# A change to a kernel

A Trainium2 kernel in Tile. Each change is traced through the code before it is run; then its result is given, and at the end why.

## The inputs

From the reference program:

~~~python
D_MODEL = 1024
BATCH = 1
SEQ = 256
DEPTH = 1
N_MEM = 256
HEAD_DIM = 64
FOX_HEADS = D_MODEL // HEAD_DIM
FOX_W = FOX_HEADS * HEAD_DIM
SB_HEADS = D_MODEL // HEAD_DIM
SB_W = SB_HEADS * HEAD_DIM
LRU_W = D_MODEL
LRU_BLOCKS = D_MODEL // HEAD_DIM
LRU_BW = LRU_W // LRU_BLOCKS
LRU_CONV = 4
LRU_C = 8.0
MEM_HEADS = 4
MEM_HD = D_MODEL // MEM_HEADS
MEM_W = MEM_HEADS * MEM_HD
N_BRANCH = 4
BRANCH_W = D_MODEL
D_FF = ((8 * D_MODEL // 3 + 255) // 256) * 256
FFN_CONV = 3
Q_BLOCK = 128
EPS = 1e-6
N_IN = 3 * FOX_W + FOX_HEADS + 2 * LRU_W + 3 * SB_W + MEM_W + N_BRANCH * D_MODEL
DEPTH_2 = 2
GRID_W = 64
CTX_LEN = 256
N_HEADS = 8
N_KV_HEADS = 2
HEAD_DIM_2 = 128
Q_PER_KV = N_HEADS // N_KV_HEADS
ROPE_THETA = 10000.0
GLA_HEADS = 4
GLA_DK = D_MODEL // 2 // GLA_HEADS
GLA_DV = D_MODEL // GLA_HEADS
GLA_RANK = 16
GLA_TAU = 16.0
GLA_CHUNK = 64
CONV_CH = D_MODEL
CONV_WIDTH = 31
D_FF_2 = -(-8 * D_MODEL // (3 * 256)) * 256
ALPHA = (2.0 * DEPTH_2) ** 0.25
def setup_inputs(seed=0):
    out = dict(first_inputs(seed))
    for name, value in second_inputs(seed + 1).items():
        if name != "x":
            out[name + "_2"] = value
    return out
def setup_inputs(seed=0):
    import zlib
    import numpy as np
    out = dict(_drawn_inputs(seed))
    spreads = {}
    factors = {'attn_norm_g': 6.676,
     'mem_norm_g': 8.0,
     'fox_q_norm_g': 8.0,
     'fox_k_norm_g': 8.0,
     'lru_conv_b': 5.65,
     'lru_b_a': 8.0,
     'lru_b_x': 8.0,
     'mem_q_norm_g': 8.0,
     'mem_k_norm_g': 8.0,
     'b_gate': 8.0,
     'ffn_norm_g': 4.93,
     'ffn_conv_b': 8.0,
     'ctx_2': 8.0,
     'c_ctx_2': 8.0,
     'b_ada_2': 6.706,
     'q_norm_2': 8.0,
     'k_norm_2': 8.0,
     'w_att_o_2': 7.4,
     'gla_w_a2_2': 8.0,
     'gla_b_a_2': 8.0,
     'gla_norm_2': 8.0,
     'conv_b_dw_2': 8.0,
     'conv_ln_g_2': 8.0,
     'conv_ln_b_2': 8.0}
    for name, (base, spread) in spreads.items():
        noise = np.random.default_rng([zlib.crc32(name.encode()), seed]).standard_normal(out[name].shape)
        drawn = base * np.exp(spread * noise) if base else spread * noise
        out[name] = jnp.asarray(drawn.astype(out[name].dtype))
    for name, factor in factors.items():
        out[name] = (out[name] * factor).astype(out[name].dtype)
    return out
~~~

## The kernel

This version passes the check below. Parts that the changes do not touch are left out, as marked.

~~~python
import math
from contextlib import ExitStack, contextmanager
import numpy as np
import concourse.bass as bass
import concourse.tile as tile
from concourse import mybir
F32 = mybir.dt.float32
F32R = mybir.dt.float32r
I32 = mybir.dt.int32
U8 = mybir.dt.uint8
AF = mybir.ActivationFunctionType
ALU = mybir.AluOpType
AX = mybir.AxisListType
P = 128
D = 1024
T = 256
KT = 8
FT = 22
EPS = 1e-6
ALPHA = 4.0 ** 0.25
# ... lines 21 to 33 left out
HALVES = ((6, 5), (6, 5))
WHOLE = ((8, 8, 6),)
# ... lines 36 to 48 left out
    for name, _, n in p:
# ... lines 50 to 71 left out
def _consts():
# ... lines 73 to 93 left out
    co, si = np.cos(ang).T, np.sin(ang).T
# ... lines 95 to 99 left out
        same = (i[:, None] // (2 * s)) == (i[None] // (2 * s))
# ... lines 101 to 103 left out
def _pack(x):
    ws = np.zeros((NUNITS, P, 1024), np.float32)
    def f(m):
        return m.reshape(KT, P, m.shape[1] // P, P).transpose(2, 1, 0, 3)
# ... lines 108 to 145 left out
    for l in range(2):
# ... lines 147 to 161 left out
        glu = col("glu")
# ... lines 163 to 213 left out
    w2 = np.zeros((2, 33, 2, 512), np.float32)
# ... lines 215 to 217 left out
        w2[l, 32] = x["gla_b_a_2"][l]
    def fm(a):
        return a.reshape(T, KT, P).transpose(2, 1, 0)
    tok = np.stack([fm(x["x"][0]), fm(x["mem"][0]), fm(x["ctx_2"][0])])
# ... lines 222 to 224 left out
class Builder:
    def __init__(self, tc, a, ctx):
        self.tc, self.nc, self.a, self.ctx = tc, tc.nc, a, ctx
        self.n_lo = 0
        ep = lambda **k: ctx.enter_context(tc.tile_pool(**k))
        self.cp = ep(name="cp", bufs=1)
        self.wp = ep(name="wp", bufs=3)
        self.mmp = ep(name="mmp", bufs=4, space=bass.MemoryType.PSUM)
        self.atp = ep(name="atp", bufs=3, space=bass.MemoryType.PSUM)
        self.stp = ep(name="stp", bufs=1, space=bass.MemoryType.PSUM)
    def act(self, out, in_, f=AF.Copy, **k):
        return self.nc.scalar.activation(out, in_, f, **k)
    def tt(self, out, a, b, op, eng=None):
        return (eng or self.nc.vector).tensor_tensor(out=out, in0=a, in1=b, op=op)
    def stt(self, out, a, s, b, op0, op1):
        return self.nc.vector.scalar_tensor_tensor(out=out, in0=a, scalar=s, in1=b, op0=op0, op1=op1)
    def ts(self, out, a, s1, s2, op0, op1=None, eng=None):
        kw = {} if op1 is None else {"op1": op1}
        return (eng or self.nc.vector).tensor_scalar(out=out, in0=a, scalar1=s1, scalar2=s2, op0=op0, **kw)
    def mm(self, out, l, r, start=True, stop=True, **k):
        return self.nc.tensor.matmul(out, lhsT=l, rhs=r, start=start, stop=stop, **k)
# ... lines 246 to 248 left out
    def pvc(self, n, i=0):
        o = PV[n][0] + i
        return self.pv[:, o:o + 1]
    def pvs(self, n):
        return self.pv[:, slice(*PV[n])]
    def cst(self, n):
        return self.cc[:, slice(*CC[n])]
    @contextmanager
    def pool(self, name, side=None):
        kw = {} if side is None else {"side": side}
        with self.tc.tile_pool(name=name, bufs=1, reuse_waits="tile", **kw) as p:
            yield p
    @contextmanager
    def phase(self, name, t1=6, t2=6, t4=0):
        old = getattr(self, "tmp", None)
        with self.pool(name) as p:
            self.tmp = (p, {"t1": t1, "t2": t2, "t4": t4})
            yield p
        self.tmp = old
    def t(self, name, w=T, rows=P):
        p, bufs = self.tmp
        tag = "t1" if w <= T else "t2" if w <= 512 else "t4"
        return p.tile([rows, w], F32, tag=tag, name=name, bufs=bufs[tag])
# ... lines 272 to 274 left out
        return self.atp.tile([P, 512], F32, tag="at", name=name)
    def st(self):
        return self.stp.tile([P, 512], F32, tag="st", name="st")
    def split(self, src, hi, lo, eng=None):
        self.act(hi, src)
        self.tt(lo, src, hi.bitcast(F32), ALU.subtract, eng or self.lo_eng())
    def psplit(self, ps, hi, lo):
        self.act(hi, ps)
        self.tt(lo, ps, hi.bitcast(F32), ALU.subtract)
    def unit(self, idx, n=1024):
        raw = self.wp.tile([P, 1024], F32, tag="raw", name="raw", bufs=3)
        self.nc.sync.dma_start(raw[:, :n], self.a["ws"][idx, :, :n])
        hi = self.wp.tile([P, 1024], F32R, tag="whi", name="whi", bufs=3)
# ... lines 288 to 290 left out
    def mm3(self, o, w, x, nk, xk, first=True, last=True):
# ... lines 292 to 300 left out
    def proj(self, name, n, h, N, evac, u0=0):
        g = 512 // N
        hh, hl = h
        for i in range(0, n, g):
            ps = self.mmp.tile([P, 512], F32, tag="mm", name="mm")
            m = min(g, n - i)
            for j in range(m):
                w = self.unit(POS[name] + u0 + i + j)
                self.mm3(ps[:, j * N:(j + 1) * N], w, (lambda k: hh[:, k], lambda k: hl[:, k]), KT, 0)
            evac(ps[:, :m * N], i)
    def proj_pair(self, name, ft, ha, hb, N):
        out = []
        ps = None
        for j, (hh, hl) in enumerate((ha, hb)):
            if N == 512 or j == 0:
                ps = self.mmp.tile([P, 512], F32, tag="mm", name="mm")
            o = ps[:, :N] if N == 512 else ps[:, j * N:(j + 1) * N]
            w = self.unit(POS[name] + 2 * ft + j)
            self.mm3(o, w, (lambda k, hh=hh: hh[:, k], lambda k, hl=hl: hl[:, k]), KT, 0)
            out.append(o)
        return out
    def proj_tok(self, name, cols, h, N, evac):
        hh, hl = h
        for c in range(cols // T):
            w = [self.unit(POS[name] + 2 * c + j) for j in range(2)]
            for t0 in range(0, N // P, 2):
                ps = self.mmp.tile([P, 512], F32, tag="mm", name="mm")
                for t in range(2):
                    o = ps[:, t * T:(t + 1) * T]
                    tok = slice((t0 + t) * P, (t0 + t + 1) * P)
                    n = 0
                    for x, part in ((hh, 0), (hl, 0), (hh, 1)):
                        for k in range(KT):
                            wk = w[k // 4][part][:, (k % 4) * T:(k % 4 + 1) * T]
                            self.mm(o, x[:, k, tok], wk, start=n == 0, stop=n == 23)
                            n += 1
                evac(ps, t0, c * T)
    def rsqrt(self, ps, w):
        v, r, t = self.t("nv", w), self.t("nr", w), self.t("nt", w)
        self.ts(v, ps, EPS, None, ALU.add)
        self.ts(r.bitcast(I32), v.bitcast(I32), -0.5, float(0x5F377000), ALU.mult, ALU.add)
        for c in (1.5009, 1.5000006):
            self.tt(t, r, r, ALU.mult)
            self.stt(t, t, -0.5, v, ALU.mult, ALU.mult)
            self.stt(r, t, c, r, ALU.add, ALU.mult)
        return r
    def mean(self, x):
        s = self.t("fsum")
        self.nc.vector.tensor_reduce(out=s, in_=x.rearrange("p f n -> p n f"), axis=AX.X, op=ALU.add)
# ... lines 350 to 382 stand in the diff
        prs = []
        for qt in range(2):
            ps = self.ps("lg")
            o = 0
            for seg in segs:
                n = seg[0].shape[-1]
                for c, (qc, kc) in enumerate(zip(q, seg)):
                    self.mm(ps[:, o:o + n], qc[:, qt * P:(qt + 1) * P], kc, start=c == 0, stop=c == len(q) - 1)
                o += n
            nm, sm, rs = self.col("nm"), self.col("sm"), self.col("rs")
            self.nc.vector.tensor_reduce(out=nm, in_=ps[:, :nk], axis=AX.X, op=ALU.max, negate=True)
            pr = self.t("pr", 512)
            self.act(pr[:, :nk], ps[:, :nk], AF.Exp, bias=nm, accum_out=sm)
            self.nc.vector.reciprocal(rs, sm)
            self.ts(pr[:, :nk], pr[:, :nk], rs, None, ALU.mult)
            prs.append(pr)
        pts = []
        for i in range(0, nkt, 2):
            ps = self.ps("pt")
            for kt in range(i, i + 2):
                for qt in range(2):
                    o = (kt - i) * T + qt * P
                    self.nc.tensor.transpose(ps[:, o:o + P], prs[qt][:, kt * P:(kt + 1) * P], self.cst("ident"))
            pt = self.t("ptsb", 512)
            (self.act if i == 0 else self.nc.vector.tensor_copy)(pt, ps)
            pts.append(pt)
        ov = self.ps("av")
        for d in range(nd):
            for kt in range(nkt):
                self.mm(ov[:, d * T:(d + 1) * T], vt(kt, d), pts[kt // 2][:, kt % 2 * T:kt % 2 * T + T], start=kt == 0,
                        stop=kt == nkt - 1)
        evac(ov)
    def block1(self, xt):
# ... lines 416 to 422 stand in the diff
            self.wl = bp.tile([P, 2, KT, P], F32, tag="wl", name="wl")
            nc.scalar.dma_start(self.wl, self.a["wl"])
            wr = self.t("wfr", P)
# ... lines 426 to 432 stand in the diff
            self.branch(1, h, y, acc, True)
            y = self.fox(h, s8, ybuf, bp)
            self.branch(0, h, y, acc, False)
            y = self.stick(h, s8, ybuf)
            self.branch(2, h, y, acc, False)
# ... lines 438 to 444 stand in the diff
            self.proj_tok("memv", D, mh, T, lambda ps, t0, c0: self.act(
                mv[:, :, c0:c0 + T], ps.rearrange("p (t c) -> p t c", t=2)))
            mq = s8("mq")
            self.proj("memq", 8, h, T, lambda ps, f: self.mem_norm(ps, mq[:, f:f + 2], self.mqg))
            y = ybuf("ymem")
            for hd in range(4):
                a, b = 2 * hd, 2 * hd + 1
                self.attend([mq[:, a], mq[:, b]], [[mk[:, a], mk[:, b]]], T,
                            lambda kt, d, hd=hd: mv[:, kt, hd * T + d * P:hd * T + (d + 1) * P], 2,
                            lambda ov, a=a, b=b: self.psplit(ov.rearrange("p (d n) -> p d n", d=2), y[0][:, a:b + 1],
                                                             y[1][:, a:b + 1]))
            self.branch(3, h, y, acc, False)
            mx = ybuf("mx")
            for f in range(KT):
                self.act(mx[0][:, f], acc[:, f], scale=0.5)
                self.stt(mx[1][:, f], acc[:, f], 0.5, mx[0][:, f].bitcast(F32), ALU.mult, ALU.subtract)
            self.proj("out", 8, mx, T, self.residual(xt))
# ... lines 462 to 469 stand in the diff
                self.act(gp[:, 2:], pg)
                c = self.t("cv")
                w = lambda i: self.pvc("fcw", i * FT + ft)
                self.ts(c, gp[:, 0:T], w(0), self.pvc("fcb", ft), ALU.mult, ALU.add)
                self.stt(c, gp[:, 1:1 + T], w(1), c, ALU.mult, ALU.add)
                self.stt(c, gp[:, 2:2 + T], w(2), c, ALU.mult, ALU.add)
                self.act(c, c, AF.Silu)
                return c
            res = self.residual(xt)
            self.ffn("gu", "dn", (hh, hl), T, WHOLE, hidden, lambda ps, f, si: res(ps, f), bp)
    def residual(self, xt):
        def f(ps, ft):
            self.tt(xt[:, ft:ft + 2], ps.rearrange("p (f n) -> p f n", n=T), xt[:, ft:ft + 2], ALU.add)
        return f
    def branch(self, n, h, y, acc, first):
        for ft in range(KT):
            pg, py = self.proj_pair(f"gb{n}", ft, h, y, T)
            t = self.t("gt")
            self.act(t, pg, AF.Tanh, bias=self.hbg[:, n * 8 + ft:n * 8 + ft + 1], scale=0.5)
# ... lines 489 to 493 left out
    def mem_norm(self, ps, out, g):
        raw, sq = self.t("hraw", 512), self.t("hsq", 512)
        self.act(raw, ps)
        self.act(sq, ps, AF.Square)
        st = self.st()
# ... lines 499 to 503 left out
    def lru(self, h, s8, ybuf, bp):
        nc = self.nc
        xc, ga = s8("xc"), s8("ga")
# ... lines 507 to 546 left out
    def fox(self, h, s8, ybuf, bp):
        nc = self.nc
        ps = self.st()
# ... lines 550 to 565 left out
        def ev(dst, g):
            def f(ps, ft):
                raw, sq = self.t("hraw", 512), self.t("hsq", 512)
                self.act(raw, ps)
                self.act(sq, ps, AF.Square)
                st = self.st()
                self.mm(st, self.cst("b64"), sq)
                r = self.rsqrt(st, 512)
                for half in range(2):
                    self.stt(dst[half][:, ft:ft + 2].rearrange("p f n -> p (f n)"), raw, g[:, half:half + 1], r,
                             ALU.mult, ALU.mult)
            return f
# ... lines 578 to 587 left out
        cm = self.cst("cmask")
        rows = ((0, P), (P, 384))
        for ft in range(KT):
# ... lines 591 to 617 left out
        self.act(out, out, AF.Exp, scale=-1.0)
        self.act(out, out, AF.Ln, bias=1.0)
    def av_pair(self, y, ft, v, pts):
        ov = self.ps("av")
        for kt in range(2):
# ... lines 623 to 645 left out
        for ft in range(KT):
# ... lines 647 to 667 left out
    def ffn(self, gu, dn, h, N, sets, hidden, down, bp):
        hb = 13 if N == 512 else 22
        base = POS[dn]
        ft = 0
        for si, chunks in enumerate(sets):
            nk = sum(chunks)
            hid = []
            for _ in range(nk):
                pg, pu = self.proj_pair(gu, ft, h, h, N)
# ... lines 677 to 685 left out
                ps = self.mmp.tile([P, 512], F32, tag="mm", name="mm")
# ... lines 687 to 695 left out
    def ada(self, l):
        nc = self.nc
        out = [self.cp.tile([P, 48], F32, tag=f"ada{l}{v}", name=f"ada{l}{v}") for v in range(2)]
        with self.phase(f"ada{l}", t1=2, t2=0):
            for g in range(6):
                ps = self.ps("ad")
                for k in range(KT):
                    raw = self.wp.tile([P, 1024], F32, tag="raw", name="wada", bufs=3)
# ... lines 704 to 712 left out
                for v in range(2):
                    src = pt[:, :T].rearrange("p (b j c) -> p j b c", b=2, j=4)[:, :, :, v]
                    o = PV[f"bada{l}"][0] + g * 8
                    self.tt(out[v][:, g * 8:(g + 1) * 8].rearrange("p (j b) -> p j b", b=2), src,
                            self.pv[:, o:o + 8].rearrange("p (j b) -> p j b", b=2), ALU.add)
                    if g in (1, 4):
                        c = out[v][:, g * 8:(g + 1) * 8]
                        self.ts(c, c, 1.0, None, ALU.add)
        return out
    def qk_norm(self, ps, w, out, g):
        raw, sq = self.t("hraw", 512)[:, :w], self.t("hsq", 512)[:, :w]
        self.act(raw, ps)
        self.act(sq, ps, AF.Square)
        st = self.st()[:, :w]
        self.mm(st, self.cst("i128"), sq)
        r = self.rsqrt(st, w)
        self.stt(out, raw, g, r, ALU.mult, ALU.mult)
    def rope(self, t):
        for i in range(0, t.shape[1], 2):
            x = t[:, i:i + 2]
            sw = self.t("rsw", 512).rearrange("p (f n) -> p f n", n=T)
            self.act(sw[:64], x[64:])
            self.act(sw[64:], x[:64])
            bc = lambda n_: self.cst(n_).unsqueeze(1).to_broadcast([P, 2, T])
# ... lines 737 to 786 stand in the diff
            for i in range(2):
                o, a = cum[:, d, i], e[:, i * T:(i + 1) * T]
                if d:
                    o, a = o[:, ::-1], a[:, ::-1]
# ... lines 791 to 797 stand in the diff
        q2 = self.t("q2", 512).rearrange("p (h n) -> p h n", h=2)
        self.ts(q2, qkp[:, :, 0], 2.0, None, ALU.mult)
        for li, sz in enumerate(LEVELS):
            nb = T // (2 * sz)
            F = self.t("gF", 1024).rearrange("p (h w n) -> p h w n", h=2, w=2)
            for i in range(2):
                v = lambda t: t.rearrange("p (b two s) -> p b two s", two=2, s=sz)
                B, C, FQ, FK = v(cum[:, 0, i]), v(cum[:, 1, i]), v(F[:, i, 0]), v(F[:, i, 1])
                sh = [P, nb, sz]
                br = B[:, :, 0, sz - 1:sz].to_broadcast(sh)
                cr = C[:, :, 1, 0:1].to_broadcast(sh)
                self.tt(FQ[:, :, 1], B[:, :, 1], br, ALU.subtract)
                self.tt(FQ[:, :, 0], C[:, :, 0], cr, ALU.subtract)
                self.tt(FK[:, :, 0], br, B[:, :, 0], ALU.subtract, nc.gpsimd)
                self.tt(FK[:, :, 1], cr, C[:, :, 1], ALU.subtract, nc.gpsimd)
            self.act(F, F, AF.Exp, scale=1.0 / 16.0)
            self.tt(F, F, qkp, ALU.mult)
# ... lines 815 to 821 left out
            elif sz == 64:
                self.act(am[:, :, 0::3], ps)
            else:
                nc.vector.copy_predicated(out=am[:, :, 0::3], mask=self.gmask(li), data=ps)
        ps = self.ps("ga").rearrange("p (h b n) -> p h b n", h=2, n=P)
        for i in range(2):
            for t in range(2):
                self.mm(ps[:, i, t], qkp[:, i, 1, t * P:(t + 1) * P], q2[:, i, t * P:(t + 1) * P])
        nc.vector.copy_predicated(out=am[:, :, 0::3], mask=self.gmask(0), data=ps)
        if S is not None:
            qb = self.t("qb", 1024).rearrange("p (d h n) -> p d h n", d=2, h=2)
            self.act(qb, cum, AF.Exp, scale=1.0 / 16.0)
            for d in range(2):
                self.tt(qb[:, d], qb[:, d], qkp[:, :, 0], ALU.mult)
        st = self.st()
        for i in range(2):
            hd = 2 * hp + i
            ov = self.ps("ov")
            for dv in range(2):
# ... lines 841 to 847 stand in the diff
                        self.mm(o, S[:, d, hd, dv * P:(dv + 1) * P], qb[:, d, i], start=False, stop=d == 1)
            sq = self.t("hsq", 512)
            self.act(sq, ov, AF.Square)
            self.act(qkp[:, i].rearrange("p d n -> p (d n)"), ov)
            for dv in range(2):
                self.mm(st[:, i * T:(i + 1) * T], self.cst("i256"), sq[:, dv * T:(dv + 1) * T], start=dv == 0,
                        stop=dv == 1)
        r = self.rsqrt(st, 512).rearrange("p (h n) -> p h n", h=2)
        for dv in range(2):
            o = qkp[:, :, dv]
# ... lines 858 to 864 stand in the diff
            self.tt(w[:, d], cum[:, d, :, e].to_broadcast([P, 2, T]), cum[:, d], ALU.subtract)
        self.act(w, w, AF.Exp, scale=1.0 / 16.0)
        for d in range(2):
            self.tt(w[:, d], w[:, d], qk[:, 2 * hp:2 * hp + 2, 1], ALU.mult)
        for i in range(2):
            hd = 2 * hp + i
            pt = self.ps("gt")
            for d in range(2):
                for jt in range(2):
                    c = (2 * d + jt) * P
                    nc.tensor.transpose(pt[:, c:c + P], w[:, d, i, jt * P:(jt + 1) * P], self.cst("ident"))
            kt = self.t("gkt", 512)
            self.act(kt, pt)
            ps = self.ps("gs").rearrange("p (d n) -> p d n", d=2)
# ... lines 879 to 1046 stand in the diff
        self.pv = cp.tile([P, NPV], F32, tag="pv", name="pv")
        nc.scalar.dma_start(self.pv, self.a["pv"])
        nc.scalar.dma_start(self.cc, self.a["cst"])
        self.gm = cp.tile([P, len(LEVELS), P], U8, tag="gm", name="gm")
# ... lines 1051 to 1056 left out
        for t, n in ((self.hbg, "bgate"), (self.hba, "lba"), (self.hbx, "lbx")):
            self.ts(t, self.pvs(n), 0.5, None, ALU.mult)
        self.spl, e = c("spl", 8), c("spe", 8)
        self.softplus_abs(e, self.pvs("lam"))
        self.ts(self.spl, self.pvs("lam"), 0.0, None, ALU.min)
        self.tt(self.spl, e, self.spl, ALU.subtract)
        self.ts(self.spl, self.spl, 4.0, None, ALU.mult)
        self.fqg = c("fqgs", 2)
        self.ts(self.fqg, self.pvs("fqg"), 0.125, None, ALU.mult)
        self.mqg = c("mqgs", 2)
        self.ts(self.mqg, self.pvs("mqg"), 1.0 / 16.0, None, ALU.mult)
        self.qns = c("qns", 2)
        for l in range(2):
            self.ts(self.qns[:, l:l + 1], self.pvc(f"qn{l}"), P ** -0.5, None, ALU.mult)
# ... lines 1071 to 1073 left out
        nc.gpsimd.memset(self.hm[64:, 1:2], 0.125)
        self.dwh = [c(f"dwh{l}", 248) for l in range(2)]
        for l in range(2):
            self.ts(self.dwh[l], self.pvs(f"dw{l}"), 0.5, None, ALU.mult)
# ... lines 1078 to 1088 stand in the diff
    def __getitem__(self, i):
        return self.t[i[1]]
def build(tc, a, out, stage="all"):
    nc = tc.nc
# ... lines 1093 to 1098 stand in the diff
        nc.sync.dma_start(xt, a["tok"][0])
        b.setup()
        if stage in ("all", "b1"):
            b.block1(xt)
        if stage == "b1":
            nc.sync.dma_start(out, xt)
# ... lines 1105 to 1137 stand in the diff
    import concourse.bacc as _bacc
    from concourse.bass_utils import run_bass_kernel_spmd as _run
    arrays = _pack({k: np.asarray(v) for k, v in inputs.items()})
    nc = _bacc.Bacc("TRN2", target_bir_lowering=False, num_devices=1)
    a = {k: nc.dram_tensor(f"in_{k}", v.shape, mybir.dt.from_np(v.dtype), kind="ExternalInput").ap()
# ... lines 1143 to 1148 left out
    return np.ascontiguousarray(got.transpose(2, 1, 0).reshape(1, T, D))
~~~

## The check

Each version is built for the chip and then run in the instruction-level simulator with its race detector on. The run must end, and the outputs must be finite and agree with the reference within bounds. A version can fail by a data race, a semaphore race, a deadlock, NaN or inf, wrong values, a read of memory that it has not written, or a refusal by the build. The simulator fills memory that was never written with NaN and refuses most reads of bytes that still belong to an earlier tile. Tile gives a tile its slot at its first write; tiles of one tag take their slots in the order in which the code first writes them, while other ready work may be reordered; a deadlock over slots is found when the kernel is built.

## Change 1, to the kernel above

~~~diff
--- before.py
+++ after.py
@@ -350,33 +350,35 @@
         ps = self.st()[:, :T]
         self.mm(ps, self.cst("i1024"), s)
         return ps
-    def mean_sq(self, x, p):
-        sq = p.tile([P, KT, T], F32, tag="sq", name="sq")
-        self.act(sq, x, AF.Square)
-        return self.mean(sq)
-    def rms_h(self, x, g, hh, hl, p):
-        r = self.rsqrt(self.mean_sq(x, p), T)
+    def mean_sq(self, x):
+        ps = self.st()[:, :T]
+        for f in range(KT):
+            sq = self.t("sq")
+            self.act(sq, x[:, f], AF.Square)
+            self.mm(ps, self.cst("i1024"), sq, start=f == 0, stop=f == KT - 1)
+        return ps
+    def rms_h(self, x, g, hh, hl):
+        r = self.rsqrt(self.mean_sq(x), T)
         for f in range(KT):
             t = self.t("ht")
             self.stt(t, x[:, f], self.pvc(g, f), r, ALU.mult, ALU.mult)
             self.split(t, hh[:, f], hl[:, f])
-    def ln_core(self, x, p, inplace=False):
+    def ln_core(self, x, xc):
         m = self.mean(x)
-        xc = x if inplace else p.tile([P, KT, T], F32, tag="xc", name="xc")
         self.tt(xc, x, m.unsqueeze(1).to_broadcast([P, KT, T]), ALU.subtract)
-        return xc, self.rsqrt(self.mean_sq(xc, p), T)
-    def modulate(self, x, sc, sh, hh, hl, p):
-        xc, r = self.ln_core(x, p)
+        return self.rsqrt(self.mean_sq(xc), T)
+    def modulate(self, x, xc, sc, sh, hh, hl):
+        r = self.ln_core(x, xc)
         for f in range(KT):
             t = self.t("ht")
             self.stt(t, xc[:, f], sc[:, f:f + 1], r, ALU.mult, ALU.mult)
             self.act(hh[:, f], t, AF.Identity, bias=sh[:, f:f + 1])
             self.stt(hl[:, f], t, sh[:, f:f + 1], hh[:, f].bitcast(F32), ALU.add, ALU.subtract)
-    def post(self, z, g, b, p):
-        xc, r = self.ln_core(z, p, True)
+    def post(self, z, g, b):
+        r = self.ln_core(z, z)
         for f in range(KT):
             t = self.t("ht")
-            self.stt(t, xc[:, f], self.pvc(g, f), r, ALU.mult, ALU.mult)
+            self.stt(t, z[:, f], self.pvc(g, f), r, ALU.mult, ALU.mult)
             self.act(z[:, f], t, AF.Identity, bias=self.pvc(b, f))
     def attend(self, q, segs, nk, vt, nd, evac):
         nkt = nk // P
@@ -416,7 +418,6 @@
         nc = self.nc
         with self.pool("b1") as bp, self.phase("b1t", t1=6, t2=8) as tp:
             s8 = lambda n: bp.tile([P, KT, T], F32, tag="s8", name=n, bufs=7)
-            big = SlotPool(s8)
             hh = bp.tile([P, KT, T], F32R, tag="hh", name="hh")
             hl = bp.tile([P, KT, T], F32R, tag="hl", name="hl")
             ybuf = lambda n: tuple(bp.tile([P, KT, T], F32R, tag="y" + q, name=n + q, bufs=2) for q in "hl")
@@ -426,7 +427,7 @@
             nc.scalar.dma_start(wr, self.a["wff"].rearrange("p k c -> p (k c)"))
             self.wff = [bp.tile([P, P], F32R, tag=f"wff{q}", name=f"wff{q}") for q in "hl"]
             self.split(wr, *self.wff, eng=nc.vector)
-            self.rms_h(xt, "attn_g", hh, hl, big)
+            self.rms_h(xt, "attn_g", hh, hl)
             h = (hh, hl)
             y = self.lru(h, s8, ybuf, bp)
             acc = bp.tile([P, KT, T], F32, tag="acc", name="acc")
@@ -438,7 +439,7 @@
             memt = s8("memt")
             nc.sync.dma_start(memt, self.a["tok"][1])
             mh = ybuf("mh")
-            self.rms_h(memt, "mem_g", *mh, big)
+            self.rms_h(memt, "mem_g", *mh)
             mk = s8("mk")
             self.proj("memk", 8, mh, T, lambda ps, f: self.mem_norm(ps, mk[:, f:f + 2], self.pvs("mkg")))
             mv = s8("mv").rearrange("p f n -> p (f n)").rearrange("p (t c) -> p t c", t=2)
@@ -462,8 +463,7 @@
         with self.pool("b1f") as bp, self.phase("b1ft", t1=10, t2=2) as tp:
             hh = bp.tile([P, KT, T], F32R, tag="hh", name="hh")
             hl = bp.tile([P, KT, T], F32R, tag="hl", name="hl")
-            with self.pool("b1n") as np_:
-                self.rms_h(xt, "ffn_g", hh, hl, np_)
+            self.rms_h(xt, "ffn_g", hh, hl)
             def hidden(ft, pg):
                 gp = bp.tile([P, 2 + T], F32, tag="gp", name="gp", bufs=3)
                 nc.gpsimd.memset(gp[:, :2], 0.0)
@@ -737,50 +737,40 @@
             self.tt(sw, sw, bc("sinx"), ALU.mult, self.nc.gpsimd)
             self.tt(x, x, bc("cosx"), ALU.mult)
             self.tt(x, x, sw, ALU.add)
-    def gla_in(self, l, h, N, qp, bp, with_q):
+    def gla_in(self, l, h, bp, with_q):
         nc = self.nc
-        ns = N // T
-        qk = [qp.tile([P, 4, 2, T], F32, tag=f"qk{s}", name=f"qk{s}") for s in range(ns)]
-        glr = bp.tile([P, N], F32, tag="glr", name="glr")
+        qk = bp.tile([P, 4, 2, T], F32, tag="C", name="qk")
+        glr = bp.tile([P, T], F32, tag="glr", name="glr")
         self.w2 = bp.tile([P, 2, 512], F32, tag="w2", name="w2")
         nc.gpsimd.memset(self.w2, 0.0)
         nc.scalar.dma_start(self.w2[:33], self.a["w2"][l])
         def ev_glr(ps, f):
             self.act(glr, ps)
             nc.gpsimd.memset(glr[32:33], 1.0)
-        self.proj(f"glr{l}", 1, h, N, ev_glr)
-        def ev(which, scale):
-            def f(ps, ft):
-                for j in range(ps.shape[-1] // T):
-                    fi, s = (ft + j, 0) if N == T else (ft, j)
-                    if which:
-                        self.act(qk[s][:, fi, which], ps[:, j * T:(j + 1) * T], scale=scale)
-                    else:
-                        self.ts(qk[s][:, fi, which], ps[:, j * T:(j + 1) * T], scale, None, ALU.mult)
-            return f
-        self.proj(f"kg{l}", 4, h, N, ev(1, 1.0))
+        self.proj(f"glr{l}", 1, h, T, ev_glr)
+        v3 = lambda ps: ps.rearrange("p (f n) -> p f n", n=T)
+        self.proj(f"kg{l}", 4, h, T, lambda ps, f: self.act(qk[:, f:f + 2, 1], v3(ps)))
         if with_q:
-            self.proj(f"qg{l}", 4, h, N, ev(0, P ** -0.5))
-        vg = bp.tile([P, 2 * ns, D], F32, tag="vg", name="vg")
-        self.proj_tok(f"vg{l}", D, h, N, lambda ps, t0, c0: self.act(
-            vg[:, t0:t0 + 2, c0:c0 + T], ps.rearrange("p (t c) -> p t c", t=2)))
+            self.proj(f"qg{l}", 4, h, T, lambda ps, f: self.act(qk[:, f:f + 2, 0], v3(ps), scale=P ** -0.5))
+        vg = bp.tile([P, 2, D], F32, tag="B", name="vg")
+        self.proj_tok(f"vg{l}", D, h, T, lambda ps, t0, c0: self.act(
+            vg[:, :, c0:c0 + T], ps.rearrange("p (t c) -> p t c", t=2)))
         return qk, vg, glr
-    def kv_in(self, l, h, N, bp):
-        kt = bp.tile([P, 2, N], F32, tag="kt", name="kt")
-        fl = kt.rearrange("p f n -> p (f n)")
-        self.proj(f"k{l}", 2, h, N, lambda ps, f: self.qk_norm(ps, 512, fl[:, f * N:f * N + 512], self.pvc(f"kn{l}")))
-        vt = bp.tile([P, N // P, T], F32, tag="vt", name="vt")
-        self.proj_tok(f"v{l}", T, h, N, lambda ps, t0, c0: self.act(
-            vt[:, t0:t0 + 2], ps.rearrange("p (t c) -> p t c", t=2)))
+    def kv_in(self, l, h, bp, tag=""):
+        kt = bp.tile([P, 2, T], F32, tag="kt" + tag, name="kt")
+        self.proj(f"k{l}", 2, h, T, lambda ps, f: self.qk_norm(ps, 512, kt.rearrange("p f n -> p (f n)"),
+                                                               self.pvc(f"kn{l}")))
+        vt = bp.tile([P, 2, T], F32, tag="vt" + tag, name="vt")
+        self.proj_tok(f"v{l}", T, h, T, lambda ps, t0, c0: self.act(vt, ps.rearrange("p (t c) -> p t c", t=2)))
         return kt, vt
-    def gates_cum(self, glr, s, hp):
+    def gates_cum(self, glr, hp):
         nc = self.nc
         cum = self.t("cum", 1024).rearrange("p (d h n) -> p d h n", d=2, h=2)
         for d in range(2):
             ps = self.ps("gz")
             for i in range(2):
                 hd = 2 * hp + i
-                self.mm(ps[:, i * T:(i + 1) * T], self.w2[:, d, hd * P:(hd + 1) * P], glr[:, s * T:(s + 1) * T])
+                self.mm(ps[:, i * T:(i + 1) * T], self.w2[:, d, hd * P:(hd + 1) * P], glr)
             e = self.t("ge", 512)
             self.softplus_abs(e, ps)
             self.stt(e, ps, 0.0, e, ALU.min, ALU.subtract)
@@ -791,7 +781,7 @@
                 nc.vector.tensor_tensor_scan(out=o, data0=self.cst("ones"), data1=a, initial=0.0, op0=ALU.mult,
                                              op1=ALU.add)
         return cum
-    def gla_pair(self, l, s, hp, qk, vg, cum, S):
+    def gla_pair(self, l, hp, qk, vg, cum, S):
         nc = self.nc
         qkp = qk[:, 2 * hp:2 * hp + 2]
         am = self.t("am", 1024).rearrange("p (h b n) -> p h b n", h=2, n=P)
@@ -841,7 +831,7 @@
                 o = ov[:, dv * T:(dv + 1) * T]
                 c = hd * T + dv * P
                 for jt in range(2):
-                    self.mm(o, vg[:, 2 * s + jt, c:c + P], am[:, i, 2 * jt:2 * jt + 2].rearrange("p b n -> p (b n)"),
+                    self.mm(o, vg[:, jt, c:c + P], am[:, i, 2 * jt:2 * jt + 2].rearrange("p b n -> p (b n)"),
                             start=jt == 0, stop=jt == 1 and S is None)
                 if S is not None:
                     for d in range(2):
@@ -858,7 +848,7 @@
             self.stt(o, o, self.pvc(f"gn{l}", dv), r, ALU.mult, ALU.mult)
     def gmask(self, i):
         return self.gm[:, i].unsqueeze(1).unsqueeze(1).to_broadcast([P, 2, 2, P])
-    def gla_state(self, s, hp, qk, vg, cum, S):
+    def gla_state(self, hp, qk, vg, cum, S):
         nc = self.nc
         w = self.t("gw", 1024).rearrange("p (d h n) -> p d h n", d=2, h=2)
         for d, e in ((0, slice(T - 1, T)), (1, slice(0, 1))):
@@ -879,168 +869,134 @@
             for d in range(2):
                 for jt in range(2):
                     c = (2 * d + jt) * P
-                    self.mm(ps[:, d], kt[:, c:c + P], vg[:, 2 * s + jt, hd * T:(hd + 1) * T], start=jt == 0,
+                    self.mm(ps[:, d], kt[:, c:c + P], vg[:, jt, hd * T:(hd + 1) * T], start=jt == 0,
                             stop=jt == 1)
             self.act(S[:, :, hd], ps)
-    def ctx_memory(self, l, xt, ada, keep):
-        with self.pool(f"cm{l}") as bp, self.phase(f"cmt{l}", t1=6, t2=8, t4=3):
-            hh = bp.tile([P, KT, T], F32R, tag="hh", name="hh")
-            hl = bp.tile([P, KT, T], F32R, tag="hl", name="hl")
-            self.modulate(xt, ada[1][:, 8:16], ada[1][:, 0:8], hh, hl, bp)
-            qk, vg, glr = self.gla_in(l, (hh, hl), T, bp, bp, False)
-            kt, vt = self.kv_in(l, (hh, hl), T, keep)
+    def ctx_memory(self, l, x, xc, ada, bp, keep):
+        hh = bp.tile([P, KT, T], F32R, tag="hh", name="hh")
+        hl = bp.tile([P, KT, T], F32R, tag="hl", name="hl")
+        self.modulate(x, xc, ada[1][:, 8:16], ada[1][:, 0:8], hh, hl)
+        qk, vg, glr = self.gla_in(l, (hh, hl), bp, False)
+        kt, vt = self.kv_in(l, (hh, hl), keep)
+        S = keep.tile([P, 2, 4, T], F32, tag="ct", name="S")
+        for hp in range(2):
+            cum = self.gates_cum(glr, hp)
+            self.gla_state(hp, qk, vg, cum, S)
+        return kt, vt, S
+    def mix(self, l, x, xd, ada, mem, bp, keep, is_x):
+        nc = self.nc
+        hh = bp.tile([P, KT, T], F32R, tag="hh", name="hh")
+        hl = bp.tile([P, KT, T], F32R, tag="hl", name="hl")
+        h = (hh, hl)
+        self.modulate(x, x, ada[:, 8:16], ada[:, 0:8], hh, hl)
+        qk, vg, glr = self.gla_in(l, h, bp, True)
+        kt, vt = self.kv_in(l, h, bp if is_x else keep, "x" if is_x else "")
+        q = bp.tile([P, KT, T], F32, tag="A", name="q")
+        fl = q.rearrange("p f n -> p (f n)")
+        self.proj(f"q{l}", 8, h, T, lambda ps, f: self.qk_norm(ps, 512, fl[:, f * T:f * T + 512],
+                                                               self.qns[:, l:l + 1]))
+        if is_x:
+            ktc, vtc, S = mem
+            self.rope(kt)
+            self.rope(q)
+        else:
             S = keep.tile([P, 2, 4, T], F32, tag="S", name="S")
-            for hp in range(2):
-                cum = self.gates_cum(glr, 0, hp)
-                self.gla_state(0, hp, qk[0], vg, cum, S)
-        return kt, vt, S
-    def layer_mix(self, l, xs, ada, mem, spill, ca):
-        nc = self.nc
-        ns = 2 if mem is None else 1
-        N = ns * T
-        mods = [ada[1], ada[0]] if ns == 2 else [ada[0]]
-        isx = lambda s: s == ns - 1
-        cols = lambda s: slice(s * T, (s + 1) * T)
-        with self.pool(f"mx{l}") as bp:
-            hh = bp.tile([P, KT, N], F32R, tag="hh", name="hh")
-            hl = bp.tile([P, KT, N], F32R, tag="hl", name="hl")
-            h = (hh, hl)
-            with self.phase(f"ln{l}", t1=8) as p:
-                for s in range(ns):
-                    x = xs(s, p)
-                    self.modulate(x, mods[s][:, 8:16], mods[s][:, 0:8], hh[:, :, cols(s)], hl[:, :, cols(s)], p)
-                    spill(s, x)
-            q = bp.tile([P, KT, N], F32, tag="q", name="q")
-            with self.pool(f"mq{l}") as bq, self.phase(f"mqt{l}", t1=4, t2=8, t4=5):
-                qk, vg, glr = self.gla_in(l, h, N, bp, bq, True)
-                kt, vt = self.kv_in(l, h, N, bq)
-                fl = q.rearrange("p f n -> p (f n)")
-                self.proj(f"q{l}", 8, h, N, lambda ps, f: self.qk_norm(ps, 512, fl[:, f * N:f * N + 512],
-                                                                       self.qns[:, l:l + 1]))
-                sx = cols(ns - 1)
-                if mem is None:
-                    S = bq.tile([P, 2, 4, T], F32, tag="S", name="S")
-                    kc = [kt[:, j, 0:T] for j in range(2)]
-                    vc = lambda t, j: vt[:, t, j * P:(j + 1) * P]
-                else:
-                    ktc, vtc, S = mem
-                    kc = [ktc[:, j] for j in range(2)]
-                    vc = lambda t, j: vtc[:, t, j * P:(j + 1) * P]
-                self.rope(kt[:, :, sx])
-                self.rope(q[:, :, sx])
-                for s in range(ns):
-                    for hp in range(2):
-                        cum = self.gates_cum(glr, s, hp)
-                        if not isx(s):
-                            self.gla_state(s, hp, qk[s], vg, cum, S)
-                        self.gla_pair(l, s, hp, qk[s], vg, cum, S if isx(s) else None)
-                for s in range(ns):
-                    c = cols(s)
-                    for hd in range(KT):
-                        j = hd // 4
-                        own = lambda t, j=j, s=s: vt[:, 2 * s + t, j * P:(j + 1) * P]
-                        segs, nk, vf = [[kt[:, j, c]]], T, lambda t, d: own(t)
-                        if isx(s):
-                            segs, nk = [[kt[:, j, c]], [kc[j]]], 512
-                            vf = lambda t, d, j=j: own(t) if t < 2 else vc(t - 2, j)
-                        self.attend([q[:, hd, c]], segs, nk, vf, 1,
-                                    lambda ov, o=q[:, hd, c]: nc.vector.tensor_copy(o, ov[:, :T]))
-            with self.pool(f"my{l}") as by, self.phase(f"myt{l}", t1=6, t2=5):
-                self.mix_out(l, h, q, qk, N, xs, mods, by, ca(by))
-    def mix_out(self, l, h, q, qk, N, xs, mods, by, ca):
-        nc = self.nc
-        ns = N // T
-        v3 = lambda t_: t_.rearrange("p (s n) -> p s n", s=ns)
-        newy = lambda: tuple(Tiles([by.tile([P, N], F32R, tag="y" + c, name="y" + c, bufs=9) for _ in range(KT)])
+        for hp in range(2):
+            cum = self.gates_cum(glr, hp)
+            if not is_x:
+                self.gla_state(hp, qk, vg, cum, S)
+            self.gla_pair(l, hp, qk, vg, cum, S if is_x else None)
+        newy = lambda: tuple(Tiles([bp.tile([P, T], F32R, tag="y" + c, name="y" + c, bufs=12) for _ in range(KT)])
                              for c in "hl")
+        ya = newy()
+        for hd in range(KT):
+            j = hd // 4
+            c = slice(j * P, (j + 1) * P)
+            if is_x:
+                segs, nk = [[kt[:, j]], [ktc[:, j]]], 512
+                vf = lambda t, d, c=c: vt[:, t, c] if t < 2 else vtc[:, t - 2, c]
+            else:
+                segs, nk = [[kt[:, j]]], T
+                vf = lambda t, d, c=c: vt[:, t, c]
+            self.attend([q[:, hd]], segs, nk, vf, 1, lambda ov, hd=hd: self.psplit(ov[:, :T], ya[0][:, hd],
+                                                                                   ya[1][:, hd]))
+        ca = bp.tile([P, KT, T], F32, tag="D", name="ca")
         for ft in range(KT):
-            pg, pa = self.proj_pair(f"glu{l}", ft, h, h, N)
-            t = self.t("gt", N)
+            pg, pa = self.proj_pair(f"glu{l}", ft, h, h, T)
+            t = self.t("gt")
             self.act(t, pg, AF.Tanh, scale=0.5)
-            yp = by.tile([P, ns, T + 30], F32, tag="yp", name="yp", bufs=3)
-            nc.gpsimd.memset(yp[:, :, :15], 0.0)
-            nc.gpsimd.memset(yp[:, :, 15 + T:], 0.0)
-            self.stt(yp[:, :, 15:15 + T], v3(t), 1.0, v3(pa), ALU.add, ALU.mult)
-            o = v3(ca[:, ft])
+            yp = bp.tile([P, T + 30], F32, tag="yp", name="yp", bufs=8)
+            nc.gpsimd.memset(yp[:, :15], 0.0)
+            nc.gpsimd.memset(yp[:, 15 + T:], 0.0)
+            self.stt(yp[:, 15:15 + T], t, 1.0, pa, ALU.add, ALU.mult)
+            o = ca[:, ft]
             w = lambda i: self.dwh[l][:, i * 8 + ft:i * 8 + ft + 1]
-            self.ts(o, yp[:, :, 0:T], w(0), self.pvc(f"dwb{l}", ft), ALU.mult, ALU.add)
+            self.ts(o, yp[:, 0:T], w(0), self.pvc(f"dwb{l}", ft), ALU.mult, ALU.add)
             for i in range(1, 31):
-                self.stt(o, yp[:, :, i:i + T], w(i), o, ALU.mult, ALU.add)
-        ya = newy()
-        for f in range(KT):
-            self.split(q[:, f], ya[0][:, f], ya[1][:, f])
+                self.stt(o, yp[:, i:i + T], w(i), o, ALU.mult, ALU.add)
         acc = q
         def gated(n, y):
             for ft in range(KT):
-                pg, py = self.proj_pair(f"gb{n}_{l}", ft, h, y, N)
-                t = self.t("gt", N)
+                pg, py = self.proj_pair(f"gb{n}_{l}", ft, h, y, T)
+                t = self.t("gt")
                 self.act(t, pg, AF.Tanh, scale=0.5)
                 if n == 0:
                     self.stt(acc[:, ft], t, 1.0, py, ALU.add, ALU.mult)
                 else:
                     self.stt(t, t, 1.0, py, ALU.add, ALU.mult)
                     self.tt(acc[:, ft], acc[:, ft], t, ALU.add, nc.gpsimd)
+        sr = bp.tile([P, KT, T], F32, tag="sr", name="sr")
+        self.proj(f"r{l}", 8, h, T, lambda ps, f: self.act(sr[:, f:f + 2].rearrange("p f n -> p (f n)"), ps, AF.Silu))
         gated(0, ya)
         yg = newy()
-        def ev_r(ps, f):
-            for j in range(2):
-                fi, s = (f + j, 0) if N == T else (f, j)
-                t = self.t("sr")
-                self.act(t, ps[:, j * T:(j + 1) * T], AF.Silu)
-                self.tt(t, t, qk[s][:, fi // 2, fi % 2], ALU.mult, nc.gpsimd)
-                c = slice(s * T, (s + 1) * T)
-                self.split(t, yg[0][:, fi][:, c], yg[1][:, fi][:, c])
-        self.proj(f"r{l}", 8, h, N, ev_r)
+        for f in range(KT):
+            self.tt(sr[:, f], sr[:, f], qk[:, f // 2, f % 2], ALU.mult, nc.gpsimd)
+            self.split(sr[:, f], yg[0][:, f], yg[1][:, f])
         gated(1, yg)
         yc = newy()
-        for s in range(ns):
-            c = slice(s * T, (s + 1) * T)
-            xc, r = self.ln_core(ca[:, :, c], by, True)
-            for f in range(KT):
-                t = self.t("ht")
-                self.stt(t, xc[:, f], self.pvc(f"clg{l}", f), r, ALU.mult, ALU.mult)
-                self.act(t, t, AF.Silu, bias=self.pvc(f"clb{l}", f))
-                self.split(t, yc[0][:, f][:, c], yc[1][:, f][:, c])
+        r = self.ln_core(ca, ca)
+        for f in range(KT):
+            t = self.t("ht")
+            self.stt(t, ca[:, f], self.pvc(f"clg{l}", f), r, ALU.mult, ALU.mult)
+            self.act(t, t, AF.Silu, bias=self.pvc(f"clb{l}", f))
+            self.split(t, yc[0][:, f], yc[1][:, f])
         gated(2, yc)
+        z = bp.tile([P, KT, T], F32, tag="B", name="z")
+        nc.sync.dma_start(z, xd)
+        self.act(z, z, scale=ALPHA)
         mx = newy()
         for f in range(KT):
             self.act(mx[0][:, f], acc[:, f], scale=0.5)
             self.stt(mx[1][:, f], acc[:, f], 0.5, mx[0][:, f].bitcast(F32), ALU.mult, ALU.subtract)
-        x2 = [xs(s, None) for s in range(ns)]
         def ev_out(ps, f):
             for j in range(2):
-                fi, s = (f + j, 0) if N == T else (f, j)
-                self.stt(x2[s][:, fi], ps[:, j * T:(j + 1) * T], mods[s][:, 16 + fi:17 + fi], x2[s][:, fi],
+                self.stt(z[:, f + j], ps[:, j * T:(j + 1) * T], ada[:, 16 + f + j:17 + f + j], z[:, f + j],
                          ALU.mult, ALU.add)
-        self.proj(f"out{l}", 8, mx, N, ev_out)
-    def layer_ffn(self, l, xs, ada):
-        nc = self.nc
+        self.proj(f"out{l}", 8, mx, T, ev_out)
+        self.post(z, f"l1g{l}", f"l1b{l}")
+        return z, (kt, vt, S)
+    def layer_ffn(self, l, xs, mods, bp):
         ns = len(xs)
         N = ns * T
-        mods = [ada[1], ada[0]] if ns == 2 else [ada[0]]
-        with self.pool(f"ff{l}") as bp:
-            hh = bp.tile([P, KT, N], F32R, tag="hh", name="hh")
-            hl = bp.tile([P, KT, N], F32R, tag="hl", name="hl")
-            with self.phase(f"fl{l}", t1=8) as p:
-                for s in range(ns):
-                    self.post(xs[s], f"l1g{l}", f"l1b{l}", p)
-                    c = slice(s * T, (s + 1) * T)
-                    self.modulate(xs[s], mods[s][:, 32:40], mods[s][:, 24:32], hh[:, :, c], hl[:, :, c], p)
-                    self.act(xs[s], xs[s], scale=ALPHA)
-            with self.phase(f"fh{l}", t1=4, t2=4) as p:
-                def hidden(ft, pg):
-                    t = self.t("cv", N)
-                    self.act(t, pg, AF.Silu)
-                    return t
-                def down(ps, f, si):
-                    for j in range(2):
-                        fi, s = (f + j, 0) if N == T else (f, j)
-                        self.stt(xs[s][:, fi], ps[:, j * T:(j + 1) * T], mods[s][:, 40 + fi:41 + fi], xs[s][:, fi],
-                                 ALU.mult, ALU.add)
-                self.ffn(f"gu{l}", f"dn{l}", (hh, hl), N, HALVES if l == 0 else WHOLE, hidden, down, p)
-        with self.phase(f"fp{l}", t1=8) as p:
-            for s in range(ns):
-                self.post(xs[s], f"l2g{l}", f"l2b{l}", p)
+        hh = bp.tile([P, KT, N], F32R, tag="hh", name="hh")
+        hl = bp.tile([P, KT, N], F32R, tag="hl", name="hl")
+        for s in range(ns):
+            c = slice(s * T, (s + 1) * T)
+            xc = bp.tile([P, KT, T], F32, tag="xc", name="xc", bufs=ns)
+            self.modulate(xs[s], xc, mods[s][:, 32:40], mods[s][:, 24:32], hh[:, :, c], hl[:, :, c])
+            self.act(xs[s], xs[s], scale=ALPHA)
+        def hidden(ft, pg):
+            t = self.t("cv", N)
+            self.act(t, pg, AF.Silu)
+            return t
+        def down(ps, f, si):
+            for j in range(2):
+                fi, s = (f + j, 0) if N == T else (f, j)
+                self.stt(xs[s][:, fi], ps[:, j * T:(j + 1) * T], mods[s][:, 40 + fi:41 + fi], xs[s][:, fi],
+                         ALU.mult, ALU.add)
+        self.ffn(f"gu{l}", f"dn{l}", (hh, hl), N, HALVES if l == 0 else WHOLE, hidden, down, bp)
+        for s in range(ns):
+            self.post(xs[s], f"l2g{l}", f"l2b{l}")
     def setup(self):
         nc, cp = self.nc, self.cp
         self.cc = cp.tile([P, NCC], F32, tag="cc", name="cc")
@@ -1078,11 +1034,6 @@
         self.sc = cp.tile([P, KT, 32], F32, tag="sc", name="sc")
         nc.gpsimd.memset(self.sc, 0.0)
         self.act(self.sc[:, :, 0:2], self.pvs("c").rearrange("p (k v) -> p k v", v=2), AF.Silu)
-class SlotPool:
-    def __init__(self, f):
-        self.f = f
-    def tile(self, shape, dtype, tag, name):
-        return self.f(name)
 class Tiles:
     def __init__(self, t):
         self.t = t
@@ -1093,6 +1044,7 @@
     with ExitStack() as ctx:
         b = Builder(tc, a, ctx)
         dp = ctx.enter_context(tc.tile_pool(name="dp", bufs=1, space=bass.MemoryType.DRAM))
+        dram = lambda n: dp.tile([P, KT, T], F32, tag=n, name=n)
         right = ExitStack()
         rp = right.enter_context(b.pool("xp", "right"))
         xt = rp.tile([P, KT, T], F32, tag="xt", name="xt")
@@ -1105,33 +1057,36 @@
             right.close()
             return
         ada0 = b.ada(0)
-        xd = dp.tile([P, KT, T], F32, tag="xd", name="xd")
+        xd, cd, zd = dram("xd"), dram("cd"), dram("zd")
         nc.sync.dma_start(xd, xt)
-        both = []
-        def xs0(s, p):
-            if p is None:
-                v = both[0][:, :, s * T:(s + 1) * T]
-                nc.sync.dma_start(v, xd if s else a["tok"][2])
-                b.act(v, v, scale=ALPHA)
-                return v
-            if s:
-                return xt
-            t = p.tile([P, KT, T], F32, tag="ct", name="ct")
-            nc.sync.dma_start(t, a["tok"][2])
-            return t
-        def ca0(_):
-            rp2 = right.enter_context(b.pool("xp2", "right"))
-            both.append(rp2.tile([P, KT, 2 * T], F32, tag="both", name="both"))
-            return both[0]
-        b.layer_mix(0, xs0, ada0, None, lambda s, x: right.close() if s else None, ca0)
-        ct, xt = [both[0][:, :, s * T:(s + 1) * T] for s in range(2)]
-        b.layer_ffn(0, [ct, xt], ada0)
+        with b.pool("m0") as bp, b.phase("m0t", t1=5, t2=6, t4=4):
+            ct = bp.tile([P, KT, T], F32, tag="B", name="ct")
+            nc.sync.dma_start(ct, a["tok"][2])
+            z, mem = b.mix(0, ct, a["tok"][2], ada0[1], None, bp, bp, False)
+            nc.sync.dma_start(cd, z)
+            z, _ = b.mix(0, xt, xd, ada0[0], mem, bp, bp, True)
+            nc.sync.dma_start(zd, z)
+        right.close()
+        rp = right.enter_context(b.pool("xq", "right"))
+        ct = rp.tile([P, KT, T], F32, tag="ct", name="ct")
+        xt = rp.tile([P, KT, T], F32, tag="xt", name="xt")
+        nc.sync.dma_start(ct, cd)
+        nc.sync.dma_start(xt, zd)
+        with b.pool("f0") as bp, b.phase("f0t", t1=7, t2=4):
+            b.layer_ffn(0, [ct, xt], [ada0[1], ada0[0]], bp)
         ada1 = b.ada(1)
-        with b.pool("keep") as keep:
-            mem = b.ctx_memory(1, ct, ada1, keep)
-            b.layer_mix(1, lambda s, p: xt, ada1, mem, lambda s, x: b.act(x, x, scale=ALPHA),
-                        lambda p: p.tile([P, KT, T], F32, tag="ca", name="ca"))
-        b.layer_ffn(1, [xt], ada1)
+        with b.pool("m1") as bp, b.phase("m1t", t1=5, t2=6, t4=4):
+            xc = bp.tile([P, KT, T], F32, tag="B", name="xc")
+            mem = b.ctx_memory(1, ct, xc, ada1, bp, rp)
+            nc.sync.dma_start(xd, xt)
+            z, _ = b.mix(1, xt, xd, ada1[0], mem, bp, bp, True)
+            nc.sync.dma_start(zd, z)
+        right.close()
+        rp = right.enter_context(b.pool("xr", "right"))
+        xt = rp.tile([P, KT, T], F32, tag="xt", name="xt")
+        nc.sync.dma_start(xt, zd)
+        with b.pool("f1") as bp, b.phase("f1t", t1=7, t2=4):
+            b.layer_ffn(1, [xt], [ada1[0]], bp)
         nc.sync.dma_start(out, xt)
         right.close()
 def kernel(**inputs):
~~~

### Trace

1. Hunks in order.
 - `mean_sq`/`rms_h`/`ln_core`/`modulate`/`post`: the 8 KiB `sq` tile becomes eight `t("sq")` tiles of tag t1, accumulated in the one "st" bank. The pool argument goes and `xc` is passed in.
 - `block1`: `SlotPool` goes; two `rms_h` calls and the b1f call change.
 - `gla_in`/`kv_in`/`gates_cum`/`gla_pair`/`gla_state`: N=T only. `qk` takes tag "C", `vg` tag "B"; the `s` index goes.
 - `ctx_memory`/`mix`: one sequence per call. Tags A, B, C, D, sr, yh/yl (12), yp (8).
 - `layer_ffn`: one pool, `xc` with bufs=ns; the first `post` moves into `mix`.
 - `build`: DRAM tiles xd, cd, zd; pools m0, xq, f0, m1, xr, f1.

2. `mean_sq`. Trip f=0 writes an `sq` in t1 and runs `self.mm(..., start=f == 0, stop=f == KT - 1)`; f=3 adds; f=7 stops. The first start clears the bank's bits and the rest accumulate, which is the rule the Trainium skill's PSUM page gives for a chain. Could another group's start clear the bank midway? "st" has one slot of 512 columns, and a tile of `stp` holds a whole bank. No other `st()` is written between f=0 and f=7.

3. Does "st" deadlock in `ln_core`? `m = self.mean(x)` holds the bank. Its only reader is the subtract `self.tt(xc, x, m...)`, which precedes the first square in code and feeds it. The bank is then released, and the f=0 matmul takes it.

4. t1 with 5 buffers. In `rsqrt` nv, nr and nt are live, and every `sq` is released by its matmul. Afterwards r stays while `ht` rotates over the other slots. At most about four are held at once, so no wait runs backwards.

5. In place: `modulate(x, x, ...)` and `ln_core(z, z)`. The subtract reads and writes the same elements at the same index, and the mean is already in PSUM. The old `post` ran the same in-place form. `tensor_tensor` has one SBUF input and one PSUM input, which is legal for VectorE. x is overwritten, so is the raw x needed later? `nc.sync.dma_start(z, xd)` fetches it again: for ct from `a["tok"][2]`, for xt from xd, written by `nc.sync.dma_start(xd, xt)` before `mix`. The in-place write is a WAR against that DMA, which Tile tracks.

6. Tag "B" in m0, one slot: ct, vg, z, vg, z. ct is last read in `modulate`, before vg's first evacuation. vg is last read in `gla_pair`, whose calls stand before the z load. The first z is last read by `dma_start(cd, z)`, before the second `mix`. Each release precedes the next first write in code. In m1 the order is xc, vg, vg, z; `gla_state` ends the first vg before `mix` starts.

7. Tags "C", "A", "D", "sr", "hh", "hl". qk is last read in the yg loop. q becomes acc, last read for mx. ca ends in the yc loop, and hh/hl end in `gated(2)`. All come before the second call's first writes. In `ctx_memory`, qk plane 0 is never written, but `gla_state` reads only `qk[:, 2*hp:2*hp+2, 1]`.

8. yh/yl, 12 slots and 8 tiles per set. ya takes 0–7 and yg's first four take 8–11. The fifth needs a ya tile, and every ya tile is read up to ft=7 of `gated(0, ya)`, which stands earlier. yc and mx repeat this after `gated(1)` and `gated(2)`. Does any set need 13 live tiles? Only one set is live when the next is written, so no.

9. Larger temporaries. t4=4: cum, am, gF and qb are live together, with gF rotating and gw released before am. That is exactly four, and qb can wait on an earlier gF. t2=6: `qk_norm` holds raw, sq, nv, nr, nt (5); `attend` with nk=512 holds two `pr` and two `ptsb` (4). `softplus_abs` is partly left out.

10. Space in m0, per partition. bp: B, hh, hl, C, A, S, D, sr = 64 KiB; y 24; yp 8×1152 B = 9; glr 1, w2 4, kt/vt/ktx/vtx 8, giving 110 KiB. Temporaries 5+12+16=33, xt 8, and wp about 36 (its low part is unseen), so 187 plus cp. The passing b1 holds s8 56, hh/hl 16, y 32, wl 8, wff 1, acc 8, t1 6, t2 16 = 143 KiB, with the same xt and wp: also 187 plus the same cp, before anything lru and fox allocate. m0 is thus no larger than a pool set that already builds, apart from tiny columns. m1 swaps S, kt, vt into rp: 8 (ct/S) + 8 + 4 + 98 + 33 + 36 = 187 again. f0: 20 + 32 + 16 + 15 + 36 plus about 52 of hidden tiles is smaller.

11. `S = keep.tile(..., tag="ct")` in rp. It is 8 KiB like ct. ct's last reader is the subtract in `ctx_memory` (its result goes to the separate xc), so S's first `self.act(S[:, :, hd], ps)` finds the slot released. kt, vt enter rp after m1 opened; cp likewise grows late by `ada1`, so late tiles are not new.

12. Indices. `proj` with N=256 gives g=2: ps is [P,512] and `v3(ps)` is [P,2,256], matching `qk[:, f:f+2, 1]` for f=0, 2. glr: m=1, ps is [P,256], matching. kv: n=2, one evacuation fills `kt` flat. `proj_tok` with cols=256 makes one trip, [P,2,256] into vt. `ev_out` reads columns 16+f+j, up to 23 at f=6, j=1. `sr[:, f] * qk[:, f//2, f%2]` keeps the old pairing of head and dv half.

13. Attention for x: `segs` are own keys then `ktc`; `vf` takes t<2 from vt, else `vtc[:, t-2, c]`, with c bound by default. Own keys and q are roped, context keys are not, as in the removed code where only `sx` columns were. `psplit` reads PSUM on ScalarE and VectorE, which both may do.

14. Modulation and norms. The context uses `ada0[1]`, x uses `ada0[0]`, and `layer_ffn` gets `[ada0[1], ada0[0]]`, as the old `mods`. The l1 `post` now closes `mix`, ahead of the ffn's modulate, once per sequence. For layer 1 xt is stored unscaled in xd and z is scaled by ALPHA once. Values keep their formula.

15. DRAM tiles xd and zd are written twice. The second `dma_start(xd, xt)` follows the first z load from it, and zd is reloaded before its next write. These are Tile tiles, so RAW and WAR waits come from their access history; completion order between DMAs is not assumed.

16. Removed names. `SlotPool`, `spill` and `both` have no printed user left. `right.close()` stands after m0 and m1 are closed, and the ExitStack is re-entered afterwards, as the old `ca0` did. `self.ffn(..., bp)` shares a pool with hh/hl, as the b1f call already does, so its unseen tags are not new beside those.

17. Forecast: no fault was met. The riskiest new access is the single "B" slot passing from ct to vg to z, closed by `gla_pair` standing before `nc.sync.dma_start(z, xd)`. The residual doubt lies in the t2 count inside the unseen `softplus_abs` and in space. A pass is expected.

Verdict before the run: it passes the check (chance of passing: 77 in 100).

### Result

The version passed the check.

## Why change 1 passed

A near version deadlocked:

~~~text
DeadlockException: Deadlock detected!
Tile z_19019 (needed by I-19020, InstDMACopy from kernel.py::965) is waiting for a slot of tag 'B' of pool 'm0' (bufs=1); all of that tag's slots are held by vg_14773.
Tile vt_15102 (needed by I-15164, InstActivation from kernel.py::236) is waiting for a slot of tag 'vt' (without tag= or offset=, a tile's tag is its name) of pool 'm0' (bufs=1); all of that tag's slots are held by vt_10219.
Tile kt_15022 (needed by I-15101, InstTensorScalarPtr from kernel.py::240) is waiting for a slot of tag 'kt' (without tag= or offset=, a tile's tag is its name) of pool 'm0' (bufs=1); all of that tag's slots are held by kt_10139.
[cut]
~~~

From that version to this one:

~~~diff
--- before.py
+++ after.py
@@ -757,9 +757,9 @@
             vg[:, :, c0:c0 + T], ps.rearrange("p (t c) -> p t c", t=2)))
         return qk, vg, glr
-    def kv_in(self, l, h, bp):
-        kt = bp.tile([P, 2, T], F32, tag="kt", name="kt")
+    def kv_in(self, l, h, bp, tag=""):
+        kt = bp.tile([P, 2, T], F32, tag="kt" + tag, name="kt")
         self.proj(f"k{l}", 2, h, T, lambda ps, f: self.qk_norm(ps, 512, kt.rearrange("p f n -> p (f n)"),
                                                                self.pvc(f"kn{l}")))
-        vt = bp.tile([P, 2, T], F32, tag="vt", name="vt")
+        vt = bp.tile([P, 2, T], F32, tag="vt" + tag, name="vt")
         self.proj_tok(f"v{l}", T, h, T, lambda ps, t0, c0: self.act(vt, ps.rearrange("p (t c) -> p t c", t=2)))
         return kt, vt
@@ -891,5 +891,5 @@
         self.modulate(x, x, ada[:, 8:16], ada[:, 0:8], hh, hl)
         qk, vg, glr = self.gla_in(l, h, bp, True)
-        kt, vt = self.kv_in(l, h, bp if is_x else keep)
+        kt, vt = self.kv_in(l, h, bp if is_x else keep, "x" if is_x else "")
         q = bp.tile([P, KT, T], F32, tag="A", name="q")
         fl = q.rearrange("p f n -> p (f n)")
~~~

The riskiest place is the key and value pair that crosses from the first `mix` call to the second. In `m0` both pass `bp` as `keep`, and `kt` and `vt` have one buffer each. The first call returns them in `mem`; the second reads them as `ktc[:, j]` and `vtc[:, t - 2, c]` in `attend`, which stands after its own `kv_in`. In code order, then, the second pair is written while the first is still to be read.

`self.kv_in(l, h, bp if is_x else keep, "x" if is_x else "")` gives the second pair tags `ktx` and `vtx`, so neither pair waits for the other.

The near version differs only there. Its message says `kt_15022` waits for tag `kt`, held by `kt_10139`, and `vt_15102` for `vt`, held by `vt_10219`. The old pair is freed only after `attend`, which needs the new pair. Likely `z_19019`, waiting on `vg_14773`, is a knock-on: the second call's `vg` has readers stuck behind.

The rule, from the message and the check's text: with one slot per tag, a tile cannot be first written while an earlier tile of that tag still has a reader that depends on the new one. In `m1` the pairs lie in different pools (`rp` and `bp`).

On a chip. No chip run of this version is shown, and a pass in the simulator leaves that open.

The trace in hindsight. The recounts hold: 64+24+9+1+4+8 = 110 KiB for `bp`, 187 with temporaries, `xt` and `wp`, and 143 for b1's own tiles.

The deciding place was not traced as a hazard. Steps 6 and 7 walk tags B, C, A, D, sr, hh, hl, but not `kt` and `vt` across the two calls. Step 10 lists "kt/vt/ktx/vtx 8" for space only, and step 17 names the "B" slot as riskiest.

The pass settles the open doubts over space and the t2 count. Step 9 leaned on the left-out `softplus_abs`, step 10 on the unseen low part of `wp`, step 16 on the unseen tags in `ffn`.

To carry over. When a function that allocates tiles in a one-buffer tag is called twice in one pool and its first result is still read in the second call, check that the second call's tile has its own tag, pool or buffer.
